# Start-up schedule of the first two weight strips: splitting unit 0 in halves, moving the low-part subtractions between VectorE and GpSimd, and reordering the first matmuls

A Trainium2 kernel in raw Bass, reviewed for correctness before it was run.

## The reference

~~~python
import jax, jax.numpy as jnp
from jax import lax
import numpy as np
D_MODEL = 2048
BATCH = 1
SEQ = 256
DEPTH = 1
DEC_BATCH = 8
DEC_SEQ = 1
PAST_LEN = 2048
PAGE_SIZE = 128
N_META = 16
N_HEADS = 8
DK = D_MODEL // 16
DV = D_MODEL // N_HEADS
D_CONV = D_MODEL
CONV_W = 3
D_FF = 11 * D_MODEL // 4
CHUNK = 128
EPS = 1e-6
D_IN_PROJ = 4 * D_CONV + 2 * N_HEADS * DK + 3 * N_HEADS * DV + 2 * N_HEADS
kernel_name = 'hybrid_shortconv_mlstm_decoder_step'
def rmsnorm(x, g):
    xf = x.astype(jnp.float32)
    y = xf * lax.rsqrt(jnp.mean(xf * xf, axis=-1, keepdims=True) + EPS)
    return (y * g.astype(jnp.float32)).astype(x.dtype)
def causal_dwconv(u, buf, w):
    t = u.shape[1]
    full = jnp.concatenate([buf.astype(u.dtype), u], axis=1)
    y = full[:, 0:t] * w[0]
    for j in range(1, CONV_W):
        y = y + full[:, j:j + t] * w[j]
    return y, full[:, t:]
def mlstm_chunk(state, inp):
    c_prev, n_prev, m_prev = state
    q, k, v, ig, lf = inp
    l = q.shape[2]
    b = jnp.cumsum(lf, axis=-1)
    causal = jnp.tril(jnp.ones((l, l), dtype=bool))
    dmat = jnp.where(causal, b[..., :, None] - b[..., None, :] + ig[..., None, :], -jnp.inf)
    m_t = jnp.maximum(b + m_prev[..., None], jnp.max(dmat, axis=-1))
    w_ts = jnp.exp(dmat - m_t[..., None])
    s = jnp.einsum('bhtd,bhsd->bhts', q, k) * w_ts
    decay = jnp.exp(b + m_prev[..., None] - m_t)
    num = decay[..., None] * jnp.einsum('bhtd,bhdv->bhtv', q, c_prev) + jnp.einsum('bhts,bhsv->bhtv', s, v)
    den = decay * jnp.einsum('bhtd,bhd->bht', q, n_prev) + jnp.sum(s, axis=-1)
    h = num / jnp.maximum(jnp.abs(den), jnp.exp(-m_t))[..., None]
    m_last = m_t[..., -1]
    g = jnp.exp(b[..., -1:] - b + ig - m_last[..., None])
    carry = jnp.exp(b[..., -1] + m_prev - m_last)
    c_new = carry[..., None, None] * c_prev + jnp.einsum('bhs,bhsd,bhsv->bhdv', g, k, v)
    n_new = carry[..., None] * n_prev + jnp.einsum('bhs,bhsd->bhd', g, k)
    return (c_new, n_new, m_last), h
def mlstm_sequence(q, k, v, ig, lf, state, first):
    state, h_first = mlstm_chunk(state, (q[:, :, :first], k[:, :, :first], v[:, :, :first],
                                         ig[:, :, :first], lf[:, :, :first]))
    rest = q.shape[2] - first
    if rest == 0:
        return h_first, state
    nc = rest // CHUNK
    def to_chunks(a):
        a = a[:, :, first:]
        a = a.reshape(a.shape[0], a.shape[1], nc, CHUNK, *a.shape[3:])
        return jnp.moveaxis(a, 2, 0)
    state, h_rest = lax.scan(mlstm_chunk, state, tuple(to_chunks(a) for a in (q, k, v, ig, lf)))
    h_rest = jnp.moveaxis(h_rest, 0, 2)
    h_rest = h_rest.reshape(h_rest.shape[0], h_rest.shape[1], rest, DV)
    return jnp.concatenate([h_first, h_rest], axis=2), state
def block(x, c0, n0, m0, sc0, fc0, first, norm1_g, w_in, b_if, w_shortconv, w_out,
          norm2_g, w_up, w_ffconv, w_down):
    bsz, t, _ = x.shape
    h = rmsnorm(x, norm1_g)
    z = h @ w_in
    sizes = (D_CONV, D_CONV, D_CONV, N_HEADS * DK, N_HEADS * DK, N_HEADS * DV,
             N_HEADS * DV, 2 * N_HEADS, D_CONV, N_HEADS * DV)
    u, cg, bg, q, k, v, o, gif, g_a, g_b = jnp.split(z, np.cumsum(sizes)[:-1].tolist(), axis=-1)
    conv_out, sc = causal_dwconv(cg * u, sc0, w_shortconv)
    a_out = bg * conv_out
    def to_heads(a, d):
        return a.reshape(bsz, t, N_HEADS, d).transpose(0, 2, 1, 3).astype(jnp.float32)
    qh = to_heads(q, DK)
    kh = to_heads(k, DK) * (DK ** -0.5)
    vh = to_heads(v, DV)
    gif = (gif + b_if).astype(jnp.float32).transpose(0, 2, 1)
    ig = gif[:, :N_HEADS]
    lf = jax.nn.log_sigmoid(gif[:, N_HEADS:])
    state0 = (c0.astype(jnp.float32), n0.astype(jnp.float32), m0.astype(jnp.float32))
    hb, (c, n, m) = mlstm_sequence(qh, kh, vh, ig, lf, state0, first)
    hb = hb.transpose(0, 2, 1, 3).reshape(bsz, t, N_HEADS * DV).astype(x.dtype)
    b_out = jax.nn.sigmoid(o) * hb
    mix = jax.nn.sigmoid(g_a) * a_out + jax.nn.sigmoid(g_b) * b_out
    x = x + mix @ w_out
    h2 = rmsnorm(x, norm2_g)
    up, fc = causal_dwconv(h2 @ w_up, fc0, w_ffconv)
    x = x + (jax.nn.silu(up[..., D_FF:]) * up[..., :D_FF]) @ w_down
    return x, c, n, m, sc, fc
def setup_inputs(seed: int = 0) -> dict:
    key = jax.random.key(seed)
    ks = jax.random.split(key, 20)
    def nrm(k, shape, scale):
        return jax.random.normal(k, shape, jnp.float32) * scale
    return {
        'x_prompt': nrm(ks[0], (BATCH, SEQ, D_MODEL), 1.0),
        'x_sample': nrm(ks[1], (DEC_BATCH, DEC_SEQ, D_MODEL), 1.0),
        'state_mlstm_C': nrm(ks[2], (DEPTH, DEC_BATCH, N_HEADS, DK, DV), DK ** -0.5),
        'state_mlstm_n': nrm(ks[3], (DEPTH, DEC_BATCH, N_HEADS, DK), DK ** -0.5),
        'state_mlstm_m': nrm(ks[4], (DEPTH, DEC_BATCH, N_HEADS), 1.0),
        'state_shortconv': nrm(ks[5], (DEPTH, DEC_BATCH, CONV_W - 1, D_CONV), 0.5),
        'state_ffnconv': nrm(ks[6], (DEPTH, DEC_BATCH, CONV_W - 1, 2 * D_FF), 0.5),
        'meta_tokens': nrm(ks[7], (N_META, D_MODEL), 1.0),
        'norm1_g': 1.0 + nrm(ks[8], (DEPTH, D_MODEL), 0.02),
        'w_in': nrm(ks[9], (DEPTH, D_MODEL, D_IN_PROJ), D_MODEL ** -0.5),
        'b_if': jnp.concatenate([nrm(ks[10], (DEPTH, N_HEADS), 0.1),
                                 3.0 + nrm(ks[11], (DEPTH, N_HEADS), 0.5)], axis=-1),
        'w_shortconv': nrm(ks[12], (DEPTH, CONV_W, D_CONV), CONV_W ** -0.5),
        'w_out': nrm(ks[13], (DEPTH, D_MODEL, D_MODEL), D_MODEL ** -0.5),
        'norm2_g': 1.0 + nrm(ks[14], (DEPTH, D_MODEL), 0.02),
        'w_up': nrm(ks[15], (DEPTH, D_MODEL, 2 * D_FF), D_MODEL ** -0.5),
        'w_ffconv': nrm(ks[16], (DEPTH, CONV_W, 2 * D_FF), CONV_W ** -0.5),
        'w_down': nrm(ks[17], (DEPTH, D_FF, D_MODEL), D_FF ** -0.5),
        'norm_f_g': 1.0 + nrm(ks[18], (D_MODEL,), 0.02),
    }
def reference(x_prompt, x_sample, state_mlstm_C, state_mlstm_n, state_mlstm_m, state_shortconv,
              state_ffnconv, meta_tokens, norm1_g, w_in, b_if, w_shortconv, w_out, norm2_g,
              w_up, w_ffconv, w_down, norm_f_g):
    bsz = x_prompt.shape[0]
    meta = jnp.broadcast_to(meta_tokens.astype(x_prompt.dtype)[None], (bsz, N_META, D_MODEL))
    xp = jnp.concatenate([meta, x_prompt], axis=1)
    xs = x_sample
    pc, pn, pm, psc, pfc = [], [], [], [], []
    sc_l, sn_l, sm_l, ssc_l, sfc_l = [], [], [], [], []
    for l in range(DEPTH):
        xp, c, n, m, sc, fc = block(
            xp,
            jnp.zeros((bsz, N_HEADS, DK, DV), jnp.float32),
            jnp.zeros((bsz, N_HEADS, DK), jnp.float32),
            jnp.zeros((bsz, N_HEADS), jnp.float32),
            jnp.zeros((bsz, CONV_W - 1, D_CONV), xp.dtype),
            jnp.zeros((bsz, CONV_W - 1, 2 * D_FF), xp.dtype),
            N_META, norm1_g[l], w_in[l], b_if[l], w_shortconv[l], w_out[l],
            norm2_g[l], w_up[l], w_ffconv[l], w_down[l])
        pc.append(c); pn.append(n); pm.append(m); psc.append(sc); pfc.append(fc)
        xs, c, n, m, sc, fc = block(
            xs, state_mlstm_C[l], state_mlstm_n[l], state_mlstm_m[l], state_shortconv[l],
            state_ffnconv[l], xs.shape[1], norm1_g[l], w_in[l], b_if[l], w_shortconv[l],
            w_out[l], norm2_g[l], w_up[l], w_ffconv[l], w_down[l])
        sc_l.append(c); sn_l.append(n); sm_l.append(m); ssc_l.append(sc); sfc_l.append(fc)
    y_prompt = rmsnorm(xp, norm_f_g)[:, N_META:]
    y_sample = rmsnorm(xs, norm_f_g)
    return (y_prompt, y_sample,
            jnp.stack(pc), jnp.stack(pn), jnp.stack(pm), jnp.stack(psc), jnp.stack(pfc),
            jnp.stack(sc_l), jnp.stack(sn_l), jnp.stack(sm_l), jnp.stack(ssc_l), jnp.stack(sfc_l))
_drawn_inputs = setup_inputs
def setup_inputs(seed=0):
    import zlib
    import numpy as np
    out = dict(_drawn_inputs(seed))
    spreads = {}
    factors = {'norm2_g': 2.904, 'norm_f_g': 2.826}
    for name, (base, spread) in spreads.items():
        noise = np.random.default_rng([zlib.crc32(name.encode()), seed]).standard_normal(out[name].shape)
        drawn = base * np.exp(spread * noise) if base else spread * noise
        out[name] = __import__('jax').numpy.asarray(drawn.astype(out[name].dtype))
    for name, factor in factors.items():
        out[name] = (out[name] * factor).astype(out[name].dtype)
    return out
~~~

## The kernel before

This version passed the check below.

Parts that the change does not touch are left out, as marked.

~~~python
import numpy as np
import concourse.bass as bass
from concourse import mybir
from contextlib import ExitStack
def hybrid_decoder_step(nc, ins, outs, scratch_rows, scratch_v, scratch_q):
    f32, f32r = mybir.dt.float32, mybir.dt.float32r
    ALU, ACT = mybir.AluOpType, mybir.ActivationFunctionType
    (x_prompt, x_sample, state_C, state_n, state_m, state_sconv, state_fconv, meta, norm1_g,
     w_in, b_if, w_sconv, w_out, norm2_g, w_up, w_fconv, w_down, norm_f_g) = ins
    (y_prompt, y_sample, p_C, p_n, p_m, p_sconv, p_fconv,
     s_C, s_n, s_m, s_sconv, s_fconv) = outs
    P = 128
    D = w_in.shape[1]
    NMETA = meta.shape[0]
    SEQ = x_prompt.shape[1]
    NS = x_sample.shape[0]
    H = state_C.shape[2]
    DK, DV = state_C.shape[3], state_C.shape[4]
    DFF = w_down.shape[1]
    EPS = 1e-6
    KSCALE = DK ** -0.5
    KT = D // P
    FT = DFF // P
    TP = NMETA + SEQ
    NT = TP + NS
    CW = w_sconv.shape[1]
    C0 = NMETA - 2 * (CW - 1)
    M0 = NMETA - (CW - 1)
    NCU = NT - C0
    NM = NT - M0
    PM = TP - M0
    NF = NT - NMETA
    T2 = TP - 2 * P
    TL = NT - 2 * P
    NLAST = CW - 1 + NS
    OU, OC, OB = 0, D, 2 * D
    OQ = 3 * D
    OK = OQ + H * DK
    OV = OK + H * DK
    OO = OV + H * DV
    OIF = OO + H * DV
    OGA = OIF + 2 * H
    OGB = OGA + D
    GS = P // NS
    JG = DK // GS
    QC = DV + 8
    PB = 6 * KT + CW * 2 * FT + 8
    KU = 8
    RING = 4
    HST = 5
    PST = 6
    CH = 2
    FC = FT // CH
    DOWN_UNITS = ((0, 8), (8, 8), (16, FC - 16))
    HEAD_U = 32
    U_B = H * HEAD_U
    U_C = U_B + 2 * KT
    U_CH = 4 * FC + 3 * KT
    S_B = U_B // 2
    S_C = S_B + KT
    S_CH = 2 * FC + KT
    U_END = U_C + CH * U_CH
    R_EM, R_ES, R_DEC, R_W, RW = PM, 2 * PM, 2 * PM + NS, 2 * PM + 2 * NS, 2 * PM + 3 * NS
# ... lines 64 to 66 left out
    WG = W2 + T2
    WN = WG + 3
    GF = 32
    GR = GF + H
    GL = 2 * GF
    GM = GL + GR
    ctx = ExitStack()
    with ctx:
        def sb(name, shape, dt=f32):
            return ctx.enter_context(nc.sbuf_tensor(name, shape, dt))
        def sem(name):
            return ctx.enter_context(nc.semaphore(name))
# ... lines 79 to 102 left out
        REGION = (nc.sbuf_usable_end - base - 64) // 32 * 32
# ... lines 104 to 221 left out
        rf, rfm, rfr = rfs[:, 0:3], rfs[:, 3:6], rfs[:, 6:9]
        hh_b = cursor[0]
        cursor[0] = 0
        hl = at("hl", [P, FC, NF], f32r)
        cursor[0] = hh_b
        hh = at("hh", [P, FC, NF], f32r)
        yt = at("yt", [P, 2, D])
        cursor[0] = FC * NF * 4
        ys = at("ys", [NS, D])
        cursor[0] = cursor_co
        uo = at("uo", [2 * FT, NLAST, P])
        bank = [ctx.enter_context(nc.psum_tensor(f"strip{i}", [P, 512], f32)) for i in range(RING)]
        aux = [ctx.enter_context(nc.psum_tensor(f"aux{i}", [P, 512], f32)) for i in range(4)]
        unit_landed = [sem(f"unit_landed{i}") for i in range(RING)]
        hi_done = sem("hi_done")
        lo_done = sem("lo_done")
        unit_used = sem("unit_used")
        evacuated = sem("evacuated")
        norm_in, params_in, states_in, gates_in = sem("norm_in"), sem("params_in"), sem("states_in"), sem("gates_in")
        x_in = [sem(f"x_in{q}") for q in range(4)]
        ends_in = sem("ends_in")
        first_lo, mp_done, bias_done = sem("first_lo"), sem("mp_done"), sem("bias_done")
        fconv_in = sem("fconv_in")
        const_done = sem("const_done")
        norm_turned, params_turned, copied = sem("norm_turned"), sem("params_turned"), sem("copied")
        x_turned, x_copied, x_kept, xh_done, xl_done = (
            sem("x_turned"), sem("x_copied"), sem("x_kept"), sem("xh_done"), sem("xl_done"))
        gw_split, gz_done, scale_done, msq_clear, bias_in = (
            sem("gw_split"), sem("gz_done"), sem("scale_done"), sem("msq_clear"), sem("bias_in"))
        ssq_done, ms_done, rms_done, rtok_done, diag_done = (
            sem("ssq_done"), sem("ms_done"), sem("rms_done"), sem("rtok_done"), sem("diag_done"))
        r_spread, r_done = sem("r_spread"), sem("r_done")
        f_turned, g_step, g_act = sem("f_turned"), sem("g_step"), sem("g_act")
        s_step, a_turned, a3_done = sem("s_step"), sem("a_turned"), sem("a3_done")
        rows_done, rows_stored, rb_in = sem("rows_done"), sem("rows_stored"), sem("rb_in")
        pre_step = sem("pre_step")
        c_first_in = sem("c_first_in")
        c_in, c_stored, vs_stored, vb_in, pc_stored = (
            sem("c_in"), sem("c_stored"), sem("vs_stored"), sem("vb_in"), sem("pc_stored"))
        arg_done, exp_done, masked, g3_done, p_done = (
            sem("arg_done"), sem("exp_done"), sem("masked"), sem("g3_done"), sem("p_done"))
        scores_done, kv_turned, kv_done, vs_done = (
            sem("scores_done"), sem("kv_turned"), sem("kv_done"), sem("vs_done"))
# ... lines 265 to 295 left out
        def _(sp):
# ... lines 297 to 304 left out
            def load(u, slot, src, kk):
                sp.wait_ge(lo_done, u + 1)
                sp.dma_start(w_raw[:, slot, 0:kk * P].rearrange("p (k n) -> p k n", k=kk),
                             src).then_inc(unit_landed[slot], 16)
            w_in_v = w_in[0].rearrange("(k p) n -> p k n", p=P)
            w_out_v = w_out[0].rearrange("(k p) n -> p k n", p=P)
# ... lines 311 to 318 left out
            def first_front():
                def first_unit(s, h, c):
                    load(2 * s + h, 2 * s + h, w_in_v[:, h * KU:(h + 1) * KU, c:c + P], KU)
                def third_unit(slot, c, h, done, value):
                    sp.wait_ge(done, value)
                    sp.dma_start(w_raw[:, slot, :].rearrange("p (k n) -> p k n", k=KU),
                                 w_in_v[:, h * KU:(h + 1) * KU, c:c + P]).then_inc(unit_landed[slot], 16)
                load_x(0)
                first_unit(0, 0, OQ)
# ... lines 328 to 364 left out
            for c in range(CH):
# ... lines 366 to 372 left out
                with sp.Fori(0, KT // 4) as i:
                    for q in range(4):
                        for h, (k, kk) in enumerate(DOWN_UNITS):
                            load(i * 12 + (u1 + 3 * q + h), (3 * q + h) % RING,
                                 w_down_v[:, c * FC + k:c * FC + k + kk, bass.ds(i * (4 * P) + q * P, P)], kk)
            for i, (t, h) in enumerate(((0, 0), (0, 1), (0, 2), (1, 2), (0, 3))):
                c = slice(h * D // 4, (h + 1) * D // 4)
                sp.wait_ge(y_done, i + 1)
                sp.dma_start(y_prompt[0, t * P:(t + 1) * P, c], yt[:, t, c]).then_inc(stored, 16)
            sp.wait_ge(y_done, 6)
            sp.dma_start(y_sample[:, 0, :], ys[:, :]).then_inc(stored, 16)
        @block.gpsimd
        def _(g):
            g.memset(ident[:, :], 0.0).then_inc(const_done, 1)
            g.memset(ones[:, :], 1.0).then_inc(const_done, 1)
            g.wait_ge(const_done, 2)
            g.affine_select(out=ident[:, :], in_=ident[:, :], compare_op=ALU.not_equal, fill=1.0,
                            base=0, pattern=[[-1, P]], channel_multiplier=1).then_inc(const_done, 1)
            g.memset(acc[:, :], 0.0).then_inc(const_done, 1)
            g.memset(msq[:, :], 1.0).then_inc(msq_clear, 1)
            g.memset(b_row[:, :], 0.0).then_inc(const_done, 1)
            g.memset(a3[:, :, :], 0.0).then_inc(const_done, 1)
            g.memset(ones_row[:, :], 1.0).then_inc(const_done, 1)
            g.memset(gws[:, :, :].bitcast(f32), 0.0).then_inc(gw_split, 1)
            for i, u in enumerate((0, 2)):
                g.wait_ge(hi_done, i + 1)
                g.tensor_tensor(w_lo[:, u, :], w_raw[:, u, :], w_hi[:, u, :].bitcast(f32), ALU.subtract)\
                 .then_inc(first_lo, 1)
            g.wait_ge(hi_done, 3)
            g.tensor_tensor(w_lo[:, 1, :], w_raw[:, 1, :], w_hi[:, 1, :].bitcast(f32), ALU.subtract)\
             .then_inc(lo_done, 2)
            g.wait_ge(gates_in, 16)
            g.wait_ge(gw_split, 1)
            for c in (0, 1):
                o = c * GF
                g.tensor_scalar(gws[:, :, o:o + H], gw[:, :, c * H:(c + 1) * H], 1.0, None, ALU.mult)\
                 .then_inc(gw_split, 1)
            g.wait_ge(gw_split, 3)
            for c in (0, 1):
                o = c * GF
                g.tensor_tensor(gws[:, :, GL + o:GL + o + H], gw[:, :, c * H:(c + 1) * H],
                                gws[:, :, o:o + H].bitcast(f32), ALU.subtract).then_inc(gw_split, 1)
            g.wait_ge(x_in[3], 16 * 3)
            g.dma_start(fc_rows[:, :, :], state_fconv[0].rearrange("b t (f p) -> (b t f) p", p=P)
                        .rearrange("(h r) p -> r h p", r=P)).then_inc(fconv_in, 16)
            g.wait_ge(gz_done, 1)
            g.wait_ge(scale_done, 1)
            g.memset(mask[:, :], 1.0).then_inc(const_done, 1)
            g.memset(arg[:, :], 0.0).then_inc(const_done, 1)
            g.memset(pt[:, :], 0.0).then_inc(const_done, 1)
            g.memset(v_tok[:, 0:2, :], 1.0).then_inc(const_done, 1)
            g.memset(v_tok[:, 2, :], 0.0).then_inc(const_done, 1)
# ... lines 425 to 450 left out
            def back(n, first=False):
# ... lines 452 to 476 left out
                for jj in range(2):
# ... lines 478 to 481 left out
                    if jj == 0:
# ... lines 483 to 491 left out
                        g.wait_ge(psum_step, ps + 5)
                        g.tensor_tensor(p_lo[:, :], wx[:, 0:NM], p_hi[:, :].bitcast(f32), ALU.subtract).then_inc(psum_step, 1)
                        g.wait_ge(vb_in, n * 32 + 32)
                        for jp in range(JG // 2):
# ... lines 496 to 543 left out
                g.wait_ge(acc_done, m + 1)
                g.tensor_tensor(acc[:, 0:NF], acc[:, 0:NF], sqs[:, 0:NF], ALU.add).then_inc(acc_done, 1)
        @block.scalar
        def _(act):
            def split_hi(u, slot, n16):
                act.wait_ge(unit_landed[slot], n16)
                act.wait_ge(unit_used, u + 1)
                act.activation(w_hi[:, slot, :], w_raw[:, slot, :], ACT.Copy).then_inc(hi_done, 1)
            def step(n, per, base_u, i):
                u4 = n * per + (base_u + i + RING)
                split_hi(u4, i % RING, n * (16 * per // RING) + 16 * ((base_u + i) // RING + 2))
            act.dma_start(var_rows[0:KT, :], norm1_g[0].rearrange("(j p) -> j p", p=P)).then_inc(norm_in, 16)
            act.dma_start(x_tok[0:NMETA, 0, :], meta).then_inc(ends_in, 16)
            act.dma_start(x_tok[T2:TL, 2, :], x_sample[:, 0, :]).then_inc(ends_in, 16)
            act.wait_ge(norm_turned, 1)
            act.activation(vecs[:, 0:KT], aux[0][:, 0:KT], ACT.Copy).then_inc(copied, 1)
            act.wait_ge(copied, 1)
            for k in range(KT):
                act.wait_ge(x_turned, k + 1)
                act.activation(xh[:, k, :], x_bank[k % 6][:, 0:NT], ACT.Copy, scale=vecs[:, k:k + 1])\
                 .then_inc(xh_done, 1)
                if k % 2 == 1:
                    act.activation(xres[:, k, :], x_bank[k % 6][:, 0:NT], ACT.Copy).then_inc(x_copied, 1)
                if k % 4 == 3:
                    for u in ((0,), (2, 1), (3,), ())[k // 4]:
                        split_hi(u, u, 16)
            def squares(j):
                r = P if j < 2 else TL
                if j > 0:
                    act.wait_ge(ssq_done, j)
                act.activation(sq_junk[0:r, :], x_tok[0:r, j, :], ACT.Square, accum_out=ssq[0:r, j:j + 1])\
                 .then_inc(ssq_done, 1)
            act.wait_ge(const_done, 5)
            act.activation(scale_t[:, :], ones[:, 0:NS], ACT.Copy, scale=KSCALE).then_inc(scale_done, 1)
            act.wait_ge(ends_in, 16 * 2)
            for q in range(4):
                act.wait_ge(x_in[q], 16 * 3)
            for j in range(3):
                squares(j)
            state_C_v = state_C[0].rearrange("b h (g j) v -> h g b (j v)", j=JG)
            s_C_v = s_C[0].rearrange("b h (g j) v -> h g b (j v)", j=JG)
            def front(n, first=False):
                for i in range(8):
                    step(n, HEAD_U, 0, i)
                    if first and i == 0:
                        act.wait_ge(ms_done, 2)
                        act.activation(rms[:, :], msq[:, :], ACT.Sqrt).then_inc(rms_done, 1)
                    if first and i == 2:
                        act.wait_ge(params_turned, 1)
                        act.activation(vecs[:, KT:], aux[0][:, KT:6 * KT + CW * 2 * FT], ACT.Copy).then_inc(copied, 1)
                        act.activation(b_col[:, :], aux[0][0:GR, PB:PB + 1], ACT.Copy).then_inc(bias_done, 1)
                        act.activation(mp[:, :], aux[0][0:H, PB + 8:PB + 8 + NS], ACT.Copy).then_inc(mp_done, 1)
                        act.wait_ge(f_turned, 1)
                        act.activation(scn[:, :], aux[2][:, 0:2 * P + NS * H], ACT.Copy).then_inc(copied, 1)
                    if first and i == 4:
                        act.wait_ge(g_step, 5)
                        act.activation(gex[GF:GR, :], gabs[GF:GR, :], ACT.Exp).then_inc(g_act, 1)
                        act.wait_ge(g_step, 6)
                        act.activation(gabs[GF:GR, :], gex[GF:GR, :], ACT.Ln).then_inc(g_act, 1)
                    if first and i == 6:
                        for t in range(2):
                            act.wait_ge(f_turned, 2 + t)
                            act.activation(fct[:, :, :, :].rearrange("p b t f -> p (b t f)")[:, 512 * t:512 * t + 512],
                                           aux[2 + t][:, :], ACT.Copy).then_inc(copied, 1)
                        act.wait_ge(f_turned, 4)
                        act.activation(fct[:, :, :, :].rearrange("p b t f -> p (b t f)")[:, 1024:11 * P],
                                       aux[0][:, 0:3 * P], ACT.Copy).then_inc(copied, 1)
                    if first and i == 6:
                        act.wait_ge(s_step, 12)
# ... lines 613 to 634 left out
            def back(n, first=False, last=False):
                j0 = n * 2
                s0 = n * 16
                for i in range(8, HEAD_U):
                    step(n, HEAD_U, 0, i)
                    if i == 9:
                        act.wait_ge(arg_done, n + 1)
                        act.activation(wx[:, :], arg[:, :], ACT.Exp).then_inc(exp_done, 1)
                        act.wait_ge(kv_turned, n + 1)
                        act.activation(v24[:, :], aux[2][0:T2 + NS, 2 * P:2 * P + DV], ACT.Copy).then_inc(vs_done, 1)
                        if not first:
                            act.wait_ge(qkd_turned, n + 1)
                            act.activation(qkd24[:, :], aux[3][0:3 * NS, QC:QC + P], ACT.Copy).then_inc(vs_done, 1)
                            store_v(n)
                            store_q(n)
# ... lines 650 to 658 left out
                    if i == 11 and first:
                        act.wait_ge(qkd_turned, n + 1)
                        act.activation(qkd24[:, :], aux[3][0:3 * NS, QC:QC + P], ACT.Copy).then_inc(vs_done, 1)
                        store_q(n)
                    if i == (12 if first else 11):
# ... lines 664 to 676 left out
                    if i == 14:
                        act.wait_ge(pc_stored, n * 16)
                        act.wait_ge(cn_done, n + 1)
                        act.activation(pc[:, :], aux[3][:, 0:DV + 1], ACT.Copy).then_inc(pc_done, 1)
                        act.wait_ge(pc_done, n + 1)
                        act.dma_start(p_C[0, 0].rearrange("h k v -> h k v")[n], pc[:, 0:DV]).then_inc(pc_stored, 16)
# ... lines 683 to 724 left out
            act.activation(no[:, :], aux[3][0:NS * H, 2 * P:3 * P], ACT.Copy)
            act.activation(pno[:, :], aux[3][0:H, 3 * P:4 * P], ACT.Copy).then_inc(last_copied, 1)
            act.wait_ge(r2_step, 1)
            act.activation(rt2[:, :], rm2[:, :], ACT.Sqrt).then_inc(r2_root, 1)
# ... lines 729 to 752 left out
            for m in range(KT):
# ... lines 754 to 756 left out
                if m == 0:
                    act.wait_ge(last_stored, 16 * 6)
                    for t in range(3):
                        act.wait_ge(up_turned, t + 1)
                        w = min(4, NLAST - 4 * t)
                        act.activation(uo[:, 4 * t:4 * t + w, :].rearrange("f t p -> f (t p)"),
                                       aux[t][0:2 * FT, 0:w * P], ACT.Copy).then_inc(up_copied, 1)
                    act.wait_ge(up_copied, 3)
                    act.dma_start(p_fconv[0, 0].rearrange("t (f p) -> f t p", p=P), uo[:, 0:CW - 1, :])\
# ... lines 766 to 770 left out
                if m % 4 == 0 and m > 0:
                    gq = m // 4 - 1
                    act.wait_ge(y_turned, 4 * (gq + 1))
                    for t in range(2):
                        act.activation(yt[:, t, 512 * gq:512 * gq + 512], aux[t][:, :], ACT.Copy)\
                         .then_inc(y_copied, 1)
                    act.activation(ys[:, 512 * gq:512 * gq + 512], aux[2][0:NS, :], ACT.Copy).then_inc(y_copied, 1)
            act.wait_ge(rf_step, 3)
            act.activation(rfr[:, :], rfm[:, :], ACT.Sqrt).then_inc(rf_root, 1)
            act.wait_ge(rf_step, 7)
            act.wait_ge(y_copied, 3 * (KT // 4 - 1))
            for i, h in enumerate((0, 1, 3)):
# ... lines 783 to 785 left out
                src = yt[:, 1, c] if h < 3 else aux[1][:, :]
                act.activation(yt[:, 1, c], src, ACT.Copy, scale=rf[:, 1:2]).then_inc(y1_done, 1)
                act.wait_ge(y1_done, i + 1)
                act.dma_start(y_prompt[0, P:2 * P, c], yt[:, 1, c]).then_inc(stored, 16)
# ... lines 790 to 794 left out
        def _(v):
            def split_lo(u, slot):
                v.wait_ge(hi_done, u + 1)
                v.tensor_tensor(w_lo[:, slot, :], w_raw[:, slot, :], w_hi[:, slot, :].bitcast(f32),
                                ALU.subtract).then_inc(lo_done, 1)
            def step(n, per, base_u, i):
                split_lo(n * per + (base_u + i + RING), i % RING)
            def take(u, b, out, c0, width):
                v.wait_ge(unit_used, used(u))
                v.tensor_tensor(out, bank[b][:, 0:width], rbc[:, c0:c0 + width], ALU.mult).then_inc(evacuated, 1)
            def refine(r, c, root, mean, out, done, d0):
                v.reciprocal(out[0:r, c], root[0:r, c]).then_inc(done, 1)
                v.wait_ge(done, d0 + 1)
                v.tensor_tensor(root[0:r, c], out[0:r, c], out[0:r, c], ALU.mult).then_inc(done, 1)
                v.wait_ge(done, d0 + 2)
                v.scalar_tensor_tensor(out=root[0:r, c], in0=root[0:r, c], scalar=-0.5, in1=mean[0:r, c],
                                       op0=ALU.mult, op1=ALU.mult).then_inc(done, 1)
                v.wait_ge(done, d0 + 3)
                v.scalar_tensor_tensor(out=out[0:r, c], in0=root[0:r, c], scalar=1.5, in1=out[0:r, c],
                                       op0=ALU.add, op1=ALU.mult).then_inc(done, 1)
            v.sem_inc(evacuated, RING)
            v.wait_ge(const_done, 3)
            v.tensor_reduce(sel[:, :], ident[:, :].rearrange("p (g b) -> p b g", b=NS), mybir.AxisListType.X, ALU.add)\
             .then_inc(sel_done, 1)
            for k in range(KT):
                v.wait_ge(xh_done, k + 1)
                if k % 2 == 1:
                    v.wait_ge(x_copied, k // 2 + 1)
                src = x_bank[k % 6][:, 0:NT] if k % 2 == 0 else xres[:, k, :]
                v.scalar_tensor_tensor(out=xl[:, k, :], in0=src, scalar=vecs[:, k:k + 1],
                                       in1=xh[:, k, :].bitcast(f32), op0=ALU.mult, op1=ALU.subtract)\
                                        .then_inc(xl_done, 1)
                if k % 2 == 0:
                    v.tensor_copy(xres[:, k, :], x_bank[k % 6][:, 0:NT]).then_inc(x_kept, 1)
            v.wait_ge(hi_done, 4)
            v.wait_ge(first_lo, 2)
            v.wait_ge(lo_done, RING + 2)
            v.tensor_tensor(w_lo[:, 3, :], w_raw[:, 3, :], w_hi[:, 3, :].bitcast(f32), ALU.subtract)\
             .then_inc(lo_done, 2)
            v.wait_ge(ssq_done, 3)
            v.wait_ge(msq_clear, 1)
            v.tensor_scalar(msq[:, 0:2], ssq[:, 0:2], 1.0 / D, EPS, ALU.mult, ALU.add).then_inc(ms_done, 1)
            v.tensor_scalar(msq[0:TL, 2:3], ssq[0:TL, 2:3], 1.0 / D, EPS, ALU.mult, ALU.add).then_inc(ms_done, 1)
            def norm_rows():
                v.wait_ge(rms_done, 1)
                refine(P, slice(0, 3), rms, msq, rtok, rtok_done, 0)
                v.wait_ge(rtok_done, 4)
                for j in range(3):
                    r = P if j < 2 else TL
                    v.tensor_scalar(diag[0:r, j, :], ident[0:r, :], rtok[0:r, j:j + 1], None, ALU.mult)\
                     .then_inc(diag_done, 1)
            def front(n, first=False):
                u0 = n * HEAD_U
                s0 = n * 16
                for i in range(8):
                    step(n, HEAD_U, 0, i)
                    if first and i == 0:
                        norm_rows()
                    if first and i == 3:
                        v.wait_ge(gz_done, 1)
                        v.tensor_copy(gabs[:, :], aux[1][GL:GM, 0:NT]).then_inc(g_step, 1)
# ... lines 856 to 861 left out
                        v.tensor_tensor(gz[:, :], gz[:, :], rbc[0:GR, :], ALU.mult).then_inc(g_step, 1)
                        v.wait_ge(bias_done, 1)
                        v.wait_ge(g_step, 3)
                        v.tensor_scalar(gz[:, :], gz[:, :], b_col[:, :], None, ALU.add).then_inc(g_step, 1)
# ... lines 866 to 869 left out
                    if first and i == 4:
# ... lines 871 to 873 left out
                        v.scalar_tensor_tensor(out=lf[:, :], in0=gz[GF:GR, :], scalar=0.0, in1=gabs[GF:GR, :],
                                               op0=ALU.min, op1=ALU.subtract).then_inc(s_step, 1)
                        v.wait_ge(s_step, 1)
                        v.tensor_tensor_scan(bcum[:, :], ones_row[:, :], lf[:, 0:TP], 0.0, ALU.mult, ALU.add)\
                         .then_inc(s_step, 1)
                        v.wait_ge(s_step, 2)
                        v.tensor_tensor(a_row[:, :], ig[:, 0:TP], bcum[:, :], ALU.subtract).then_inc(s_step, 1)
                        v.wait_ge(s_step, 3)
                        v.tensor_tensor_scan(a_max[:, :], ones_row[:, :], a_row[:, :], 0.0, ALU.mult, ALU.max)\
                         .then_inc(s_step, 1)
                        v.wait_ge(mp_done, 1)
                        v.tensor_tensor(lf_m[:, :], lf[:, TP:NT], mp[:, :], ALU.add).then_inc(s_step, 1)
                        v.wait_ge(s_step, 5)
# ... lines 887 to 912 left out
            def back(n):
# ... lines 914 to 918 left out
                for i in range(8, HEAD_U):
# ... lines 920 to 980 left out
                    for jj in range(2):
# ... lines 982 to 997 left out
                        if (k == 24 and jj == 0) or (k == 19 and jj == 1):
# ... lines 999 to 1002 left out
                            v.tensor_tensor(ml[:, bass.ds(j, 1), :].rearrange("p a t -> p (a t)"), mx[:, :],
                                            mh[:, bass.ds(j, 1), :].rearrange("p a t -> p (a t)").bitcast(f32),
                                            ALU.subtract).then_inc(mix_split, 1)
            front(0, first=True)
            with v.Fori(0, H - 1) as n:
# ... lines 1008 to 1015 left out
            with v.Fori(0, KT // 4) as n:
                for q in range(4):
                    m = n * 4 + q
                    step(n, 8, U_B, 2 * q)
                    v.wait_ge(unit_used, used(n * 8 + (U_B + 2 * q + 1)))
                    v.wait_ge(sq_done, m + 1)
                    v.wait_ge(x2g_step, m * 2 + 1)
# ... lines 1023 to 1028 left out
                    v.scalar_tensor_tensor(out=tile_of(xl, m, 0, NM), in0=x2s[:, :], scalar=col(1, m),
                                           in1=tile_of(xh, m, 0, NM).bitcast(f32), op0=ALU.mult,
                                           op1=ALU.subtract).then_inc(x2g_step, 1)
                    step(n, 8, U_B, 2 * q + 1)
            v.wait_ge(r2_spread, 1)
# ... lines 1034 to 1037 left out
            for c in range(CH):
                u0 = U_C + c * U_CH
                s0 = S_C + c * S_CH
                with v.Fori(0, FC // 2) as n:
                    for p in range(2):
# ... lines 1043 to 1072 left out
                        v.tensor_tensor(tile_of(hl, fl, 0, NF), hid[:, :], tile_of(hh, fl, 0, NF).bitcast(f32),
                                        ALU.subtract).then_inc(hid_split, 1)
                u1 = u0 + 4 * FC
                s1 = s0 + 2 * FC
                if c == 0:
                    with v.Fori(0, KT // 4) as n:
                        for q in range(4):
                            step(n, 12, u1, 3 * q)
                            step(n, 12, u1, 3 * q + 1)
                            v.wait_ge(unit_used, used(n * 12 + (u1 + 3 * q + 2)))
                            m = n * 4 + q
                            v.tensor_tensor(tile_of(xres, m, NMETA, NT), bank[q][:, 0:NF], tile_of(xres, m, NMETA, NT),
# ... lines 1085 to 1087 left out
            for m in range(KT):
                for i in range(3):
                    if u1 + 3 * m + i + RING < U_END:
                        step(0, 12, u1, 3 * m + i)
                v.wait_ge(unit_used, used(u1 + 3 * m + 2))
                if m >= 2:
                    v.wait_ge(sq_done, KT + m)
# ... lines 1095 to 1119 left out
        def _(pe):
# ... lines 1121 to 1137 left out
                    pe.wait_ge(x_copied, free // 2)
                def part(k, j):
                    n = P if j < 2 else TL
                    return turn(x_bank[k % 6][:, j * P:j * P + n], x_tok[0:n, j, k * P:(k + 1) * P], n)
                if lo == 0:
                    for k in range(lo, hi):
                        part(k, 1)
                    pe.wait_ge(ends_in, 16 * 2)
                    for k in range(lo, hi):
                        part(k, 0)
                    for k in range(lo, hi):
                        part(k, 2).then_inc(x_turned, 1)
                else:
                    for k in range(lo, hi):
                        part(k, 2)
                    for k in range(lo, hi):
                        part(k, 0)
                        part(k, 1).then_inc(x_turned, 1)
            def first_hi(s, lo, hi):
                c0 = M0 if s == 0 else 0
                for k in range(lo, hi):
                    if k % KU == 0:
                        pe.wait_ge(hi_done, 1 + s + 2 * (k // KU))
                    pe.wait_ge(xl_done, k + 1)
                    w = slice(k % KU * P, (k % KU + 1) * P)
                    for t, xt in enumerate((xh, xl)):
                        mm = pe.matmul(bank[s][:, 0:NT - c0], w_hi[:, 2 * s + k // KU, w], xt[:, k, c0:NT],
                                       start=(k == 0 and t == 0), stop=False)
                return mm
            def first_lo_part(s, lo, hi, last=False):
                c0 = M0 if s == 0 else 0
                h = lo // KU
                if h == 0:
                    pe.wait_ge(first_lo, s + 1)
                else:
                    pe.wait_ge(lo_done, RING + 2 * (s + 1))
                for k in range(lo, hi):
                    pe.wait_ge(xh_done, k + 1)
                    mm = pe.matmul(bank[s][:, 0:NT - c0], w_lo[:, 2 * s + h, (k - h * KU) * P:(k - h * KU + 1) * P],
                                   xh[:, k, c0:NT], start=False, stop=(last and k == KT - 1))
                return mm
            def gates(lo, hi):
                for k in range(lo, hi):
                    for t, xt in enumerate((xh, xl)):
                        mm = pe.matmul(aux[1][0:GM, 0:NT], gws[:, k, :], xt[:, k, :], start=(k == 0 and t == 0),
                                       stop=(k == KT - 1 and t == 1))
                return mm
            turn_x(0, 4)
            warm(6)
            first_hi(0, 0, 4)
            turn_x(4, 8)
            first_lo_part(0, 0, 4)
            first_hi(0, 4, 8)
            first_lo_part(0, 4, 8).then_inc(unit_used, 1)
            first_hi(1, 0, 8)
            turn_x(8, 12)
            first_lo_part(1, 0, 8)
            turn_x(12, 16)
            first_hi(0, 8, 12)
            first_lo_part(0, 8, 12)
            first_hi(1, 8, 12)
            first_hi(0, 12, 16)
            first_lo_part(0, 12, 16, True).then_inc(unit_used, 2)
            first_hi(1, 12, 16)
            first_lo_part(1, 8, 16, True).then_inc(unit_used, 1)
            pe.wait_ge(x_kept, KT // 2)
            pe.wait_ge(x_copied, KT // 2)
            pe.wait_ge(gw_split, 5)
            gates(0, KT).then_inc(gz_done, 1)
            pe.wait_ge(params_in, 16 * 4)
            turn(aux[0][:, 0:6 * KT], var_rows[:, :], 6 * KT)
            for t in range(CW):
                c = 6 * KT + t * 2 * FT
                turn(aux[0][:, c:c + 2 * FT], wf_rows[:, t, :], 2 * FT)
            pe.wait_ge(bias_in, 16 * 2)
            pe.wait_ge(states_in, 48)
            turn(aux[0][0:GR, PB:PB + 1], b_row[:, :], 1)
            turn(aux[0][0:H, PB + 8:PB + 8 + NS], m_rows[:, :], NS).then_inc(params_turned, 1)
# ... lines 1216 to 1218 left out
            def unit(u, slot, b, k0, kk, rh, rl, c0, c1, first, last, waits=(), frees=1):
                pe.wait_ge(hi_done, u + 1)
                for k in range(kk):
                    for at_k, sm, value in waits:
                        if at_k == k:
                            pe.wait_ge(sm, value)
                    w = slice(k * P, (k + 1) * P)
                    for t, xt in enumerate((rh, rl)):
                        pe.matmul(bank[b][:, 0:c1 - c0], w_hi[:, slot, w], xt[:, k0 + k, c0:c1],
                                  start=(first and k == 0 and t == 0), stop=False)
                pe.wait_ge(lo_done, u + 1 + RING)
                for k in range(kk):
                    w = slice(k * P, (k + 1) * P)
                    mm = pe.matmul(bank[b][:, 0:c1 - c0], w_lo[:, slot, w], rh[:, k0 + k, c0:c1],
                                   start=False, stop=(last and k == kk - 1))
                if frees:
                    mm.then_inc(unit_used, frees)
            def strip(s, u, i, b, rh, rl, c0, c1, need=(), between=None):
                for h in range(2):
                    if h == 1 and between is not None:
                        between()
                    waits = [(k - h * KU, sm, x) for k, sm, x in need if k // KU == h]
                    if h == 1:
                        waits.append((2, evacuated, s + 2))
                    unit(u + h, (i + h) % RING, b, h * KU, KU, rh, rl, c0, c1, h == 0, h == 1, waits)
            def tiles_ready(done, per, start, n):
                return [(0, done, start + per * (n // 2)), (n // 2, done, start + per * (n - 2)),
# ... lines 1246 to 1333 left out
            def out_unit(q, h, waits, frees):
                unit(U_B + 2 * q + h, 2 * q + h, q, h * KU, KU, mh, ml, 0, NM, h == 0, h == 1, waits, frees)
            out_unit(0, 0, ((0, mix_split, KT),), 1)
            out_unit(1, 0, ((0, evacuated, S_B + 2),), 0)
# ... lines 1338 to 1353 left out
            def down_strip(c, i, q, need=(), bank_free=None):
                u = i * 12 + (U_C + c * U_CH + 4 * FC + 3 * q)
                for h, (k, kk) in enumerate(DOWN_UNITS):
                    waits = [(x - k, sm, value) for x, sm, value in need if k <= x < k + kk]
                    if h == 2 and bank_free is not None:
                        waits.append((2,) + bank_free)
                    unit(u + h, (3 * q + h) % RING, q, k, kk, hh, hl, 0, NF, h == 0, h == len(DOWN_UNITS) - 1, waits)
            for c in range(CH):
                if c == 0:
# ... lines 1363 to 1410 left out
_INS = ['x_prompt', 'x_sample', 'state_mlstm_C', 'state_mlstm_n', 'state_mlstm_m', 'state_shortconv',
# ... lines 1412 to 1420 left out
def kernel(**inputs):
# ... lines 1422 to 1427 left out
    ins = [nc.dram_tensor(f"in_{n}", arrays[n].shape, f32, kind="ExternalInput").ap() for n in _INS]
    outs = [nc.dram_tensor(f"out_{i}", s, f32, kind="ExternalOutput").ap() for i, s in enumerate(out_shapes(arrays))]
    nb, heads, _, dv = arrays['state_mlstm_C'].shape[1:]
    seq_w = arrays['x_prompt'].shape[1] + arrays['w_shortconv'].shape[1] - 1
    rows = nc.dram_tensor("scratch_rows", (heads, 2 * seq_w + 3 * nb), f32, kind="Internal").ap()
    vrows = nc.dram_tensor("scratch_v", (heads, nb * dv), f32, kind="Internal").ap()
    qrows = nc.dram_tensor("scratch_q", (heads, nb * 3 * arrays['state_mlstm_C'].shape[3]), f32, kind="Internal").ap()
# ... lines 1435 to 1438 left out
~~~

## The change

The change aims to let TensorE start its first projection matmuls sooner. ScalarE rounds unit 0 in two halves, with `half_hi` announcing the first, so matmuls for k 0 to 3 can begin before the whole unit is rounded. VectorE takes the low part of unit 0 inside its x loop, and GpSimd takes units 2, 1 and 3. The TensorE order is interleaved so that both strips have work while later x tiles and low parts are still being made.

~~~diff
--- before.py
+++ after.py
@@ -239,9 +239,9 @@
         evacuated = sem("evacuated")
         norm_in, params_in, states_in, gates_in = sem("norm_in"), sem("params_in"), sem("states_in"), sem("gates_in")
         x_in = [sem(f"x_in{q}") for q in range(4)]
         ends_in = sem("ends_in")
-        first_lo, mp_done, bias_done = sem("first_lo"), sem("mp_done"), sem("bias_done")
+        half_hi, first_lo, mp_done, bias_done = sem("half_hi"), sem("first_lo"), sem("mp_done"), sem("bias_done")
         fconv_in = sem("fconv_in")
         const_done = sem("const_done")
         norm_turned, params_turned, copied = sem("norm_turned"), sem("params_turned"), sem("copied")
         x_turned, x_copied, x_kept, xh_done, xl_done = (
@@ -393,15 +393,16 @@
             g.memset(b_row[:, :], 0.0).then_inc(const_done, 1)
             g.memset(a3[:, :, :], 0.0).then_inc(const_done, 1)
             g.memset(ones_row[:, :], 1.0).then_inc(const_done, 1)
             g.memset(gws[:, :, :].bitcast(f32), 0.0).then_inc(gw_split, 1)
-            for i, u in enumerate((0, 2)):
-                g.wait_ge(hi_done, i + 1)
+            g.wait_ge(hi_done, 2)
+            g.wait_ge(first_lo, 1)
+            g.tensor_tensor(w_lo[:, 2, :], w_raw[:, 2, :], w_hi[:, 2, :].bitcast(f32), ALU.subtract)\
+             .then_inc(first_lo, 1)
+            for i, u in enumerate((1, 3)):
+                g.wait_ge(hi_done, i + 3)
                 g.tensor_tensor(w_lo[:, u, :], w_raw[:, u, :], w_hi[:, u, :].bitcast(f32), ALU.subtract)\
-                 .then_inc(first_lo, 1)
-            g.wait_ge(hi_done, 3)
-            g.tensor_tensor(w_lo[:, 1, :], w_raw[:, 1, :], w_hi[:, 1, :].bitcast(f32), ALU.subtract)\
-             .then_inc(lo_done, 2)
+                 .then_inc(lo_done, 2)
             g.wait_ge(gates_in, 16)
             g.wait_ge(gw_split, 1)
             for c in (0, 1):
                 o = c * GF
@@ -561,13 +562,18 @@
             for k in range(KT):
                 act.wait_ge(x_turned, k + 1)
                 act.activation(xh[:, k, :], x_bank[k % 6][:, 0:NT], ACT.Copy, scale=vecs[:, k:k + 1])\
                  .then_inc(xh_done, 1)
+                if k == 3:
+                    act.wait_ge(unit_landed[0], 16)
+                    act.activation(w_hi[:, 0, 0:KU * P // 2], w_raw[:, 0, 0:KU * P // 2], ACT.Copy).then_inc(half_hi, 1)
                 if k % 2 == 1:
                     act.activation(xres[:, k, :], x_bank[k % 6][:, 0:NT], ACT.Copy).then_inc(x_copied, 1)
-                if k % 4 == 3:
-                    for u in ((0,), (2, 1), (3,), ())[k // 4]:
-                        split_hi(u, u, 16)
+                if k == 3:
+                    act.activation(w_hi[:, 0, KU * P // 2:], w_raw[:, 0, KU * P // 2:], ACT.Copy).then_inc(hi_done, 1)
+                if k in (3, 7, 11):
+                    u = {3: 2, 7: 1, 11: 3}[k]
+                    split_hi(u, u, 16)
             def squares(j):
                 r = P if j < 2 else TL
                 if j > 0:
                     act.wait_ge(ssq_done, j)
@@ -825,13 +831,13 @@
                                        in1=xh[:, k, :].bitcast(f32), op0=ALU.mult, op1=ALU.subtract)\
                                         .then_inc(xl_done, 1)
                 if k % 2 == 0:
                     v.tensor_copy(xres[:, k, :], x_bank[k % 6][:, 0:NT]).then_inc(x_kept, 1)
-            v.wait_ge(hi_done, 4)
-            v.wait_ge(first_lo, 2)
-            v.wait_ge(lo_done, RING + 2)
-            v.tensor_tensor(w_lo[:, 3, :], w_raw[:, 3, :], w_hi[:, 3, :].bitcast(f32), ALU.subtract)\
-             .then_inc(lo_done, 2)
+                if k == 3:
+                    v.wait_ge(half_hi, 1)
+                    v.wait_ge(hi_done, 1)
+                    v.tensor_tensor(w_lo[:, 0, :], w_raw[:, 0, :], w_hi[:, 0, :].bitcast(f32), ALU.subtract)\
+                     .then_inc(first_lo, 1)
             v.wait_ge(ssq_done, 3)
             v.wait_ge(msq_clear, 1)
             v.tensor_scalar(msq[:, 0:2], ssq[:, 0:2], 1.0 / D, EPS, ALU.mult, ALU.add).then_inc(ms_done, 1)
             v.tensor_scalar(msq[0:TL, 2:3], ssq[0:TL, 2:3], 1.0 / D, EPS, ALU.mult, ALU.add).then_inc(ms_done, 1)
@@ -1155,9 +1161,11 @@
                         part(k, 1).then_inc(x_turned, 1)
             def first_hi(s, lo, hi):
                 c0 = M0 if s == 0 else 0
                 for k in range(lo, hi):
-                    if k % KU == 0:
+                    if s == 0 and k == 0:
+                        pe.wait_ge(half_hi, 1)
+                    elif k % KU == 0 or (s == 0 and k == 4):
                         pe.wait_ge(hi_done, 1 + s + 2 * (k // KU))
                     pe.wait_ge(xl_done, k + 1)
                     w = slice(k % KU * P, (k % KU + 1) * P)
                     for t, xt in enumerate((xh, xl)):
@@ -1186,13 +1194,16 @@
             warm(6)
             first_hi(0, 0, 4)
             turn_x(4, 8)
             first_lo_part(0, 0, 4)
-            first_hi(0, 4, 8)
-            first_lo_part(0, 4, 8).then_inc(unit_used, 1)
-            first_hi(1, 0, 8)
+            first_hi(1, 0, 4)
+            first_hi(0, 4, 6)
+            first_lo_part(0, 4, 8)
+            first_hi(0, 6, 8).then_inc(unit_used, 1)
+            first_lo_part(1, 0, 4)
             turn_x(8, 12)
-            first_lo_part(1, 0, 8)
+            first_hi(1, 4, 8)
+            first_lo_part(1, 4, 8)
             turn_x(12, 16)
             first_hi(0, 8, 12)
             first_lo_part(0, 8, 12)
             first_hi(1, 8, 12)
~~~

## The check

The check is the build for the chip, then a run in the instruction-level simulator with its race detector on. The run must end, and the outputs must be finite and agree with the reference within bounds. The ways it can end:

A. it passes
B. a data race: two accesses to the same memory (SBUF, PSUM or DRAM) that nothing orders, a PSUM bank conflict among them
C. a semaphore race: a wait that different increments can meet, or an increment or clear that is not ordered with a wait and can change what the wait sees
D. deadlock or hang: instructions wait on each other for ever, whether the build finds the cycle, the simulator stops, or the run times out
E. NaN or inf turns up in an output or on the way
F. wrong values: finite, but they differ from the reference by more than the check allows
G. a read of memory that was never written or still holds another tile's data, or an access out of bounds
H. the build refuses the kernel: no space, an operand or instruction that the hardware rules do not allow, or a check of the builder such as low-precision accumulation
I. the chip stops the program with an error

## The review, before the run

**Halves of unit 0.** `w_hi[:, 0, 0:KU * P // 2]` covers columns 0 to 511, which is k 0 to 3. `first_hi(0, 0, 4)` waits `half_hi` 1, and k = 4 waits `hi_done` 1. VectorE waits on both before it subtracts the whole slot. Safe.

**`hi_done` order.** ScalarE produces units 0, 2, 1, 3 as values 1 to 4. TensorE waits `1 + s + 2 * (k // KU)`, which maps to the same units. GpSimd waits 2 for slot 2, then `i + 3` for slots 1 and 3. Correct.

**`first_lo`.** VectorE makes 1 (slot 0). GpSimd waits `first_lo` 1 before it makes 2 (slot 2), so the two producers are ordered.

**`unit_used`.** The +1 moves to `first_hi(0, 6, 8)`, which is now the last use of slot 0. The +2 still follows every use of slots 1 and 2, and the last +1 follows slot 3. Safe.

**PSUM accumulation.** Each strip starts only at its own k = 0, t = 0 and stops at its final low-part matmul. Banks 0 and 1 are separate. Every hi×xh, hi×xl and lo×xh term is still issued exactly once.

**Deadlock.** VectorE at k = 3 needs `hi_done` 1, which ScalarE gives after its own k = 3 work. `turn_x(4, 8)` comes before the wait on `first_lo` 1. `turn_x(8, 12)` and `turn_x(12, 16)` depend on copies that do not need the later low parts. No cycle was found.

**`lo_done`, the least trusted place.** Let R = RING, the starting credit. GpSimd now adds 2 for slot 1 and 2 for slot 3. VectorE adds 1 for unit 4 in `front(0)`, through `split_lo`, and 1 for unit 5 next.

The old code ordered the two producers. VectorE waited `v.wait_ge(lo_done, RING + 2)` and added the slot 3 increment itself, so its later steps followed by program order. Those lines are gone, and no wait on `lo_done` replaces them.

VectorE reaches unit 4 through these waits:
- `ssq_done` and `msq_clear`. The second is an early GpSimd memset.
- `hi_done` 5, which needs `unit_used` 5 and `unit_landed[0]` 32.
- `unit_used` 5 is the +1 on `first_hi(0, 6, 8)`, before any TensorE wait on `lo_done`.
- The slot 0 reload should need only `first_lo` 1; its call is not shown.

None of these proves that GpSimd has finished slot 1 or slot 3.

TensorE waits `lo_done >= R + 4` before it reads `w_lo[:, 3, :]`. Two histories reach that value:
- slot 1 (+2) and slot 3 (+2), as intended;
- slot 1 (+2), unit 4 (+1) and unit 5 (+1), with slot 3 unfinished.

The second is reachable. Unit 5 needs `unit_used` 6, and the +2 after `first_lo_part(0, 12, 16, True)` gives R + 3 = 7. That point needs only `lo_done` R + 2. The reload of slot 1 presumably needs the same.

The loads suffer too. `load` for unit 6 waits R + 3, which either unit 4 or slot 3 can supply. `load` for unit 7 waits R + 4 and overwrites `w_raw[:, 3, :]`, which GpSimd may still be reading.

The R + 2 wait is sound, because unit 5 cannot finish before it and unit 4 alone adds 1.

**Timing.** ScalarE has four x tiles and three 2048-wide squares between `hi_done` 4 and 5. By the Trainium skill's "ScalarE: Activation LUTs", one such square costs about 1.9 µs. GpSimd needs roughly 2.3 µs for a 1024-element subtraction, scaling from "GPSIMD Engine Reference". The intended history is therefore likely in a run, and the values would be right. The missing order between the producers remains for a detector to report.

**Numerics, shapes, build.** The same subtractions run on the same dtypes, and the half-slot copies are plain contiguous slices. Nothing new there.

Chances: A 16%, B 9%, C 70%, D 2%, E 0.5%, F 1%, G 0.5%, H 0.5%, I 0.5%.
Forecast: C.

## The result

The version failed with a semaphore race.

~~~text
SemaphoreRace: DVE (I-2569) increments semaphore 105:lo_done from 9 to 10 and is not ordered after SP (I-185)'s wait for it >= 8, which can be met by Pool (I-974) (incremented it to 8) and also by this update: on hardware the wait may pass after either.
~~~

## The repair

A later version passed the same check. Against the failing version:

~~~diff
--- before.py
+++ after.py
@@ -831,18 +831,19 @@
                                        in1=xh[:, k, :].bitcast(f32), op0=ALU.mult, op1=ALU.subtract)\
                                         .then_inc(xl_done, 1)
                 if k % 2 == 0:
                     v.tensor_copy(xres[:, k, :], x_bank[k % 6][:, 0:NT]).then_inc(x_kept, 1)
                 if k == 3:
                     v.wait_ge(half_hi, 1)
                     v.wait_ge(hi_done, 1)
                     v.tensor_tensor(w_lo[:, 0, :], w_raw[:, 0, :], w_hi[:, 0, :].bitcast(f32), ALU.subtract)\
                      .then_inc(first_lo, 1)
+            v.wait_ge(lo_done, RING + 4)
             v.wait_ge(ssq_done, 3)
             v.wait_ge(msq_clear, 1)
             v.tensor_scalar(msq[:, 0:2], ssq[:, 0:2], 1.0 / D, EPS, ALU.mult, ALU.add).then_inc(ms_done, 1)
             v.tensor_scalar(msq[0:TL, 2:3], ssq[0:TL, 2:3], 1.0 / D, EPS, ALU.mult, ALU.add).then_inc(ms_done, 1)
             def norm_rows():
                 v.wait_ge(rms_done, 1)
                 refine(P, slice(0, 3), rms, msq, rtok, rtok_done, 0)
                 v.wait_ge(rtok_done, 4)
                 for j in range(3):
~~~

## Why

**The fault.** `lo_done` lost the order between its two producers. The change leaves slot 1 with GpSimd and gives it slot 3 too, each with `.then_inc(lo_done, 2)`. It deletes VectorE's `v.wait_ge(lo_done, RING + 2)` and VectorE's own slot 3 subtraction. VectorE still adds 1 per unit through `split_lo`, starting with unit 4 in `front(0, first=True)`, and no wait on `lo_done` now stands in front of that.

**The arithmetic.** `RING` is 4. The line that gives the starting credit is left out, but the values in the message fit a start of 4:
- GpSimd slot 1: 4 to 6.
- GpSimd slot 3: 6 to 8, the Pool increment in the message.
- VectorE unit 4 (`step` with `n` = 0, `i` = 0): 8 to 9.
- VectorE unit 5 (`i` = 1): 9 to 10, the increment in the message.

The simulated run therefore took the intended order. The detector objects that another order is allowed. With slot 3 unfinished, the sum 4 + 2 + 1 + 1 is also 8, so SP's wait for 8 can be met by unit 5. Unit 4 alone would bring the count only to 7, which fits the report naming the second VectorE increment.

Nothing visible holds unit 5 back until slot 3 is done. VectorE waits for `hi_done` 6, for which ScalarE needs `unit_used` 6 and the reload of slot 1. The increment of 2 after `first_lo_part(0, 12, 16, True)` takes `unit_used` past 6. That point needs `lo_done` 6, which slot 1 alone supplies.

**Before the change.** VectorE waited for 6, added the slot 3 increment itself, and only then went on to units 4 and 5. Its own program order kept the values in sequence.

**The repair.** One line does it: `v.wait_ge(lo_done, RING + 4)` after the x loop. VectorE has not yet added anything to `lo_done` there, so, in the printed code, only GpSimd's two increments can bring it from the starting 4 to 8. GpSimd's slot 3 subtraction therefore completes before VectorE adds 9 and 10, and neither can be what satisfies a wait for 8.

This is a cure, not only silence for the check. No wait for 8 can now pass with slot 3 unfinished, whether it is SP's or TensorE's `pe.wait_ge(lo_done, RING + 2 * (s + 1))` with s = 1. The price is that VectorE's norm work also waits for slot 3.

The repair leaves `half_hi`, the split copy of unit 0, the `first_lo` chain and the new matmul order as they were, and that version passed. None of them is the fault.

**Not settled.** SP's call that waits for 8 is left out. It may go through `load` for unit 7 or through `third_unit` with `lo_done`. The reload of slot 3 is the natural reading, not a printed fact. The message reports one pair, so whether the detector would also have named TensorE's wait is not shown. A version that keeps the move to GpSimd but counts the start-up units on a semaphore of their own is not run.

## On a chip

Possibly: if GpSimd is late with slot 3, TensorE can read an unfinished `w_lo[:, 3, :]`, and the reload of slot 3, if that is what SP's wait for 8 guards, can overwrite `w_raw[:, 3, :]` while GpSimd still reads it, giving wrong values without an error. This rests on the code, on the tool's words that on hardware the wait may pass after either, and on the Trainium skill's "Trainium Architecture — The Big Picture", by which engines are ordered only through semaphores. No run shows a chip taking that order, and the simulated run did not.

## The review in hindsight

The review named the cause and chose the right letter. The deciding step was to ask what the deleted `v.wait_ge(lo_done, RING + 2)` had been ordering, and then to list both sums that reach R + 4: two GpSimd increments of 2, or slot 1 with units 4 and 5. The tool named the last increment of that second history, unit 5's, but against SP's wait for 8, which the review gave to `load` for unit 7, and not against TensorE's wait, for which the review listed the sums. The review also traced that `unit_used` 6 does not require slot 3. Its view that a run would probably take the intended order agrees with the values in the message.

One small flaw: "`load` for unit 6 waits R + 3, which either unit 4 or slot 3 can supply" is stated flatly. The printed `third_unit` helper takes its semaphore and value as arguments, and its calls are left out, so the reload of slot 2 may wait on something else. The review gave that caveat for slot 0 and dropped it here. The message confirms a wait for 8 only.

## What to carry to other kernels

When work moves from one engine to another, list every engine that increments the same counting semaphore and ask what orders their increments. A removed wait may have been that order, even when it looks like a mere data dependency. For each threshold, try every sum of increments that can reach it, with the late producer missing. A run that takes the intended order does not clear the code, because the code may allow another order, which hardware may take and which the detector judged here although it did not occur.
